# A change to a kernel

A Trainium2 kernel in Tile for eight cores. Each change is traced through the code before it is run; then its result is given, and at the end why.

## The reference

~~~python
import jax, jax.numpy as jnp
from jax import lax
import numpy as np
D_MODEL = 2048
BATCH = 1
SEQ = 512
DEPTH = 1
CHUNK = 64
MIX_WIDTH = D_MODEL
POOL_WIDTH = MIX_WIDTH // 2
POOL_WINDOWS = (2, 4, 8, 16)
POOL_GROUP = POOL_WIDTH // len(POOL_WINDOWS)
HGRN_WIDTH = MIX_WIDTH - POOL_WIDTH
HGRN_HEAD_DIM = 128
HGRN_HEADS = HGRN_WIDTH // HGRN_HEAD_DIM
IN_WIDTH = POOL_WIDTH + 4 * HGRN_WIDTH
D_FF = 4 * D_MODEL
EPS = 1e-6
kernel_name = "hybrid_pool_hgrn2_sandwich_block"
def rmsnorm(x, w):
    xf = x.astype(jnp.float32)
    r = xf * lax.rsqrt(jnp.mean(xf * xf, axis=-1, keepdims=True) + EPS)
    return (r * w.astype(jnp.float32)).astype(x.dtype)
def pool_mixer(u, pool_w, pool_b, pool_scale):
    B, S, _ = u.shape
    uf = u.astype(jnp.float32)
    c = jnp.cumsum(uf, axis=1)
    pos = jnp.arange(S)
    outs = []
    for j, w in enumerate(POOL_WINDOWS):
        sl = slice(j * POOL_GROUP, (j + 1) * POOL_GROUP)
        cj = c[..., sl]
        shifted = jnp.pad(cj, ((0, 0), (w, 0), (0, 0)))[:, :S]
        cnt = jnp.minimum(pos + 1, w).astype(jnp.float32)[None, :, None]
        dj = ((cj - shifted) / cnt - uf[..., sl]).astype(u.dtype)
        outs.append(dj @ pool_w[j] + pool_b[j])
    return jnp.concatenate(outs, axis=-1) * pool_scale
def hgrn2_chunk_scan(q, k, v, logf):
    B, S, H, Dk = q.shape
    Dv = v.shape[-1]
    N = S // CHUNK
    def to_chunks(a):
        return a.reshape(B, N, CHUNK, H, a.shape[-1]).transpose(1, 0, 3, 2, 4)
    causal = jnp.tril(jnp.ones((CHUNK, CHUNK), dtype=bool))[None, None, :, :, None]
    def step(state, inp):
        q_c, k_c, v_c, g_c = inp
        b = jnp.cumsum(g_c, axis=2)
        o_inter = jnp.einsum('bhtd,bhde->bhte', q_c * jnp.exp(b), state)
        diff = b[:, :, :, None, :] - b[:, :, None, :, :]
        decay = jnp.exp(jnp.where(causal, diff, -jnp.inf))
        scores = jnp.einsum('bhtd,bhsd,bhtsd->bhts', q_c, k_c, decay)
        o_intra = jnp.einsum('bhts,bhse->bhte', scores, v_c)
        b_last = b[:, :, -1:, :]
        new_state = jnp.exp(b_last[:, :, 0, :])[..., None] * state + jnp.einsum(
            'bhsd,bhse->bhde', k_c * jnp.exp(b_last - b), v_c)
        return new_state, o_inter + o_intra
    init = jnp.zeros((B, H, Dk, Dv), jnp.float32)
    _, o = lax.scan(step, init, (to_chunks(q), to_chunks(k), to_chunks(v), to_chunks(logf)))
    return o.transpose(1, 0, 3, 2, 4).reshape(B, S, H, Dv)
def hgrn2_mixer(q, f_pre, i, g, lb, norm_w):
    B, S, _ = q.shape
    shp = (B, S, HGRN_HEADS, HGRN_HEAD_DIM)
    qf = q.astype(jnp.float32).reshape(shp)
    vf = i.astype(jnp.float32).reshape(shp)
    sig = jax.nn.sigmoid(f_pre.astype(jnp.float32)).reshape(shp)
    lbh = lb.reshape(HGRN_HEADS, HGRN_HEAD_DIM)
    f = lbh + (1.0 - lbh) * sig
    k = (1.0 - lbh) * (1.0 - sig)
    o = hgrn2_chunk_scan(qf, k, vf, jnp.log(f))
    o = o * jax.nn.sigmoid(g.astype(jnp.float32)).reshape(shp)
    o = o * lax.rsqrt(jnp.mean(o * o, axis=-1, keepdims=True) + EPS)
    o = o * norm_w.astype(jnp.float32).reshape(HGRN_HEADS, HGRN_HEAD_DIM)
    return o.reshape(B, S, HGRN_WIDTH).astype(q.dtype)
def setup_float32(seed: int = 0) -> dict:
    key = jax.random.key(0)
    ks = jax.random.split(key, 16)
    f32 = jnp.float32
    nrm = lambda k, s, sc: jax.random.normal(k, s, f32) * sc
    gain = lambda k, s: 1.0 + 0.05 * jax.random.normal(k, s, f32)
    return {
        "x": jax.random.normal(ks[0], (BATCH, SEQ, D_MODEL), f32),
        "w_in": nrm(ks[1], (DEPTH, D_MODEL, IN_WIDTH), D_MODEL ** -0.5),
        "pool_w": nrm(ks[2], (DEPTH, len(POOL_WINDOWS), POOL_GROUP, POOL_GROUP), POOL_GROUP ** -0.5),
        "pool_b": nrm(ks[3], (DEPTH, len(POOL_WINDOWS), POOL_GROUP), 0.02),
        "pool_scale": gain(ks[4], (DEPTH, POOL_WIDTH)),
        "lb_logits": nrm(ks[5], (DEPTH + 1, HGRN_WIDTH), 0.5),
        "hgrn_norm_w": gain(ks[6], (DEPTH, HGRN_WIDTH)),
        "w_out": nrm(ks[7], (DEPTH, MIX_WIDTH, D_MODEL), MIX_WIDTH ** -0.5),
        "norm_mix_pre": gain(ks[8], (DEPTH, D_MODEL)),
        "norm_mix_post": gain(ks[9], (DEPTH, D_MODEL)),
        "norm_mlp_pre": gain(ks[10], (DEPTH, D_MODEL)),
        "norm_mlp_post": gain(ks[11], (DEPTH, D_MODEL)),
        "w_mlp_in": nrm(ks[12], (DEPTH, D_MODEL, D_FF), D_MODEL ** -0.5),
        "w_mlp_out": nrm(ks[13], (DEPTH, D_FF, D_MODEL), D_FF ** -0.5),
    }
def reference_float32(x, w_in, pool_w, pool_b, pool_scale, lb_logits, hgrn_norm_w, w_out,
              norm_mix_pre, norm_mix_post, norm_mlp_pre, norm_mlp_post,
              w_mlp_in, w_mlp_out):
    lb_all = jnp.cumsum(jax.nn.softmax(lb_logits.astype(jnp.float32), axis=0), axis=0)
    P, H4 = POOL_WIDTH, HGRN_WIDTH
    for l in range(DEPTH):
        h = rmsnorm(x, norm_mix_pre[l])
        proj = h @ w_in[l]
        u_pool = proj[..., :P]
        q = proj[..., P:P + H4]
        f_pre = proj[..., P + H4:P + 2 * H4]
        i = proj[..., P + 2 * H4:P + 3 * H4]
        g = proj[..., P + 3 * H4:P + 4 * H4]
        y_pool = pool_mixer(u_pool, pool_w[l], pool_b[l], pool_scale[l])
        y_hgrn = hgrn2_mixer(q, f_pre, i, g, lb_all[l], hgrn_norm_w[l])
        mix = jnp.concatenate([y_pool, y_hgrn], axis=-1) @ w_out[l]
        x = x + rmsnorm(mix, norm_mix_post[l])
        h = rmsnorm(x, norm_mlp_pre[l])
        ff = jnp.square(jax.nn.relu(h @ w_mlp_in[l])) @ w_mlp_out[l]
        x = x + rmsnorm(ff, norm_mlp_post[l])
    return x
_drawn_inputs = setup_float32
def setup_float32(seed=0):
    import zlib
    import numpy as np
    out = dict(_drawn_inputs(seed))
    spreads = {}
    factors = {'pool_b': 5.34}
    for name, (base, spread) in spreads.items():
        noise = np.random.default_rng([zlib.crc32(name.encode()), seed]).standard_normal(out[name].shape)
        drawn = base * np.exp(spread * noise) if base else spread * noise
        out[name] = __import__('jax').numpy.asarray(drawn.astype(out[name].dtype))
    for name, factor in factors.items():
        out[name] = (out[name] * factor).astype(out[name].dtype)
    return out
def setup_inputs():
    return {k: jnp.asarray(v).astype(jnp.bfloat16) for k, v in setup_float32(0).items()}
def reference(**inputs):
    out = reference_float32(**{k: v.astype(jnp.float32) for k, v in inputs.items()})
    return jax.tree.map(lambda v: v.astype(jnp.bfloat16), out)
~~~

## The kernel

This version passes the check below. Parts that the changes do not touch are left out, as marked.

~~~python
import numpy as np
import ml_dtypes
import concourse.bass as bass
from concourse import mybir
ALL = ("core_a", "core_b", "hbm")
GROUPS = [list(range(8))]
BF = mybir.dt.bfloat16
F32 = mybir.dt.float32
ACT = mybir.ActivationFunctionType
ALU = mybir.AluOpType
EPS = 1e-6
LN_EXP_SET = 6
def input_shard_spec():
    return {
        "x": (None, ALL, None),
        "pool_w": (None, ("core_a", "core_b"), None, "hbm"),
        "pool_b": (None, ("core_a", "core_b"), "hbm"),
        "pool_scale": (None, ALL),
        "lb_logits": (None, ALL),
        "hgrn_norm_w": (None, ALL),
        "w_out": (None, None, ALL),
        "norm_mix_post": (None, ALL),
        "norm_mlp_pre": (None, ALL),
        "norm_mlp_post": (None, ALL),
        "w_mlp_in": (None, None, ALL),
        "w_mlp_out": (None, None, ALL),
    }
def _tables():
    i = np.arange(128)
    bands = []
    for core in range(8):
        w = 2 ** (core // 2 + 1)
        d = i[None, :] - i[:, None]
        diag = ((d >= 0) & (d < w)) / w - (d == 0)
        prev = (d + 128 < w) / w
        cnt = np.minimum(i + 1, w)[None, :]
        first = ((d >= 0) & (d < w)) / cnt - (d == 0)
        bands.append(np.concatenate([diag, prev, first], axis=1))
    to = lambda a: np.asarray(a, dtype=np.float32).astype(ml_dtypes.bfloat16)
    return to(np.stack(bands))
def kernel(tc, ins, outs):
    nc = tc.nc
    v, s, g, pe = nc.vector, nc.scalar, nc.gpsimd, nc.tensor
    out = outs[0]
    band_np = _tables()
    band_d = nc.inline_tensor(band_np, name="band_table")
    pid = nc.partition_id()
    ET = mybir.EngineType
    with (
        tc.sbuf_pool(name="keep", bufs=1) as keep,
        tc.psum_pool(name="acc", bufs=5) as pacc,
        tc.psum_pool(name="pss", bufs=3) as pss,
    ):
        xrow = keep.tile([64, 2048], BF, name="xrow", tag="xrow")
        nc.scalar.dma_start(out=xrow[:], in_=ins["x"][0])
        vt0 = keep.tile([18, 128], BF, name="vt0")
        nc.scalar.dma_start(out=vt0[0:16], in_=ins["norm_mix_pre"][0].rearrange("(k p) -> k p", p=128))
        nc.scalar.add_instruction(
            mybir.InstLoadActFuncSet(name=nc.get_next_instruction_name(), act_func_set_id=LN_EXP_SET, ins=[], outs=[])
        )
        nc.scalar.dma_start(out=vt0[16:18], in_=ins["lb_logits"][:, :])
        ident_t = keep.tile([128, 128], BF, name="ident")
        ident = ident_t[:]
        g.memset(ident, 1.0)
        g.affine_select(
            out=ident, in_=ident, pattern=[[-1, 128]], compare_op=ALU.is_equal, fill=0.0, base=0, channel_multiplier=1
        )
        cons = keep.tile([128, 128], BF, name="cons")
        scr = keep.tile([1, 64], BF, name="scr")
        gates = [0]
        def gate(ap):
            n = gates[0]
            gates[0] += 1
            nc.sync.dma_start(out=scr[0:1, 4 * n : 4 * n + 4], in_=ap)
        win = keep.tile([128, 16, 640], BF, name="win", tag="win")
        wv = ins["w_in"][0].rearrange("(k p) (s c) -> p k s c", p=128, s=5)
        my = bass.ds(pid * 128, 128)
        F_, Q_, G_, U_, I_ = 0, 128, 256, 384, 512
        SEC = {F_: 2, Q_: 1, G_: 4, U_: 0, I_: 3}
        def load_win(dst, c):
            ks = slice(4 * c, 4 * c + 4)
            nc.sync.dma_start(out=win[:, ks, dst : dst + 128], in_=wv[:, ks, SEC[dst], my])
        xw = keep.tile([128, 16, 512], BF, name="xw")
        xtr = keep.tile([128, 8, 2, 64], BF, name="xtr")
        rrow = keep.tile([1, 2, 8, 64], BF, name="rrow")
        ra = [keep.tile([128, 2, 8, 256], BF, name=f"ra{h}") for h in range(2)]
        zr = [keep.tile([128, 2, 8, 256], BF, name=f"zr{h}") for h in range(2)]
        st = [keep.tile([8, 256], BF, name=f"st{h}") for h in range(2)]
        xst = [keep.tile([128, 8, 2], F32, name=f"xst{h}") for h in range(2)]
        fst = [keep.tile([128, 8, 2 if i == 3 else 1], F32, name=f"fst{i}") for i in range(4)]
        x2all = keep.tile([128, 8, 256], BF, name="x2all")
        fresh = [keep.tile([128, 8, 2, 256], BF, name=f"fresh{i}") for i in range(4)]
        xwf = xw[:].rearrange("p a b -> p (a b)")
        pair = lambda ap: ap.rearrange("p (r n t) -> p r n t", r=8, n=2)
        raf = [t[:].rearrange("p a b c -> p (a b c)") for t in ra]
        ffr = [
            [pair(raf[0]), pair(xwf[:, 0:4096]), pair(xwf[:, 4096:8192]), fresh[0][:]],
            [pair(raf[1]), fresh[1][:], fresh[2][:], fresh[3][:]],
        ]
        rd = [fresh[h][:].rearrange("p r n t -> p (r n t)")[:, 0:2048].rearrange("p (r t) -> p r t", r=8) for h in range(2)]
        fin = [zr[i // 2][:, i % 2] for i in range(4)]
        ident32 = keep.tile([128, 128], F32, name="ident32")
        v.tensor_copy(out=ident32[:], in_=ident)
        one8 = keep.tile([8, 128], BF, name="one8")
        v.memset(one8[:], 1.0)
        mean8 = keep.tile([8, 128], BF, name="mean8")
        v.memset(mean8[:], 1.0 / 2048)
        eps_t = keep.tile([128, 1], F32, name="eps_t")
        v.memset(eps_t[:], EPS)
        def rsqrt(o, i, scale):
            s.activation(o, i, ACT.Ln, bias=eps_t[0 : i.shape[0]], scale=scale)
            s.activation(o, o, ACT.Exp, scale=-0.5)
        with tc.collective(
            replica_groups=GROUPS,
            shared_outs=[t[:] for t in (xw, xtr, rrow, *ra, *zr, x2all, *st, *xst, *fst, *fresh)],
            sems=34,
        ) as cc, tc.manual_schedule(engines={ET.PE, ET.Activation, ET.DVE, ET.Pool, ET.SP}):
            sems = list(cc.sems)
            def send(dst, src, pat, kind="repeat"):
                sem = sems.pop(0)
                inc = cc.remote_dma_broadcast_einops(dst, src, remote_sem=sem, **{kind: pat})
                cc.wait_inc(sem, inc, acquire=[dst])
            with tc.sbuf_pool(name="hg", bufs=1) as hg:
                T = lambda n, dt=F32, shape=(128, 512), **k: hg.tile(list(shape), dt, name=n, **k)
                for c in range(4):
                    load_win(F_, c)
                k128 = T("k128", BF, (128, 4, 128))
                q128 = T("q128", BF, (128, 4, 128))
                k64 = T("k64", BF, (128, 4, 256))
                one = keep.tile([128, 1], BF, name="one")
                g.memset(one[:], 1.0)
                avg_t = keep.tile([128, 128], BF, name="avg_t")
                g.memset(avg_t[:], 1.0 / 128)
                avg = avg_t[:]
                for t in (k128, q128, k64):
                    g.memset(t[:], 0.0)
                g.memset(cons[:], 1.0)
                g.affine_select(
                    out=cons[:], in_=cons[:], pattern=[[1, 128]], compare_op=ALU.is_ge, fill=0.0, base=0, channel_multiplier=-1
                )
                g.affine_select(
                    out=cons[:], in_=cons[:], pattern=[[-16, 8], [0, 16]], compare_op=ALU.is_ge, fill=0.0, base=0,
                    channel_multiplier=1,
                )
                rr = T("rr", F32, (64, 1))
                junk = T("junk", BF, (64, 2048), tag="k32")
                s.activation(junk[:], xrow[:], ACT.Square, accum_out=rr[:])
                rsqrt(rr[:], rr[:], 1.0 / 2048)
                xtl = keep.tile([128, 16, 64], BF, name="xtl", tag="xtl")
                xraw = keep.tile([128, 16, 64], BF, name="xraw", tag="xraw")
                praw = pss.tile([128, 16, 64], BF, name="praw", tag="ps")
                pv0 = pss.tile([128, 18], BF, name="pv0", tag="ps")
                for k in range(16):
                    pe.transpose(praw[:, k, :], xrow[:, 128 * k : 128 * k + 128], ident[0:64, 0:64])
                    if k == 3:
                        pe.transpose(pv0[:], vt0[:], ident[0:18, 0:18])
                wpre = keep.tile([128, 18], F32, name="wpre")
                v.tensor_copy(out=wpre[:], in_=pv0[:])
                def gather_x(ks):
                    send(
                        xw[:, ks, :].rearrange("p k (r t) -> p k r t", r=8), xtl[:, ks, :], "R p k t -> S p k R t",
                    )
                XP = (slice(0, 4), slice(4, 9), slice(9, 14), slice(14, 16))
                for ks in XP:
                    v.tensor_tensor(
                        out=xtl[:, ks, :], in0=praw[:, ks, :],
                        in1=wpre[:, ks].unsqueeze(2).to_broadcast([128, ks.stop - ks.start, 64]), op=ALU.mult,
                    )
                    if ks in XP[:2]:
                        gather_x(ks)
                warm = pacc.tile([128, 512], F32, name="warm", tag="acc")
                def warm_up(n):
                    for _ in range(n):
                        pe.matmul(warm[:], k128[:, 0, :], k128[:].rearrange("p a b -> p (a b)"), start=True, stop=True)
                warm_up(3)
                prow = pss.tile([1, 64], F32, name="prow", tag="ps")
                pe.transpose(prow[:], rr[:], ident32[0:64, 0:64])
                rhl = keep.tile([1, 2, 64], BF, name="rhl")
                warm_up(4)
                v.tensor_copy(out=rhl[:, 0, :], in_=prow[:])
                v.tensor_tensor(out=rhl[:, 1, :], in0=prow[:], in1=rhl[:, 0, :], op=ALU.subtract)
                send(rrow[:], rhl[:], "R p n t -> S p n R t")
                gather_x(XP[2])
                gather_x(XP[3])
                for c in range(4):
                    s.copy(out=xraw[:, 4 * c : 4 * c + 4, :], in_=praw[:, 4 * c : 4 * c + 4, :])
                vt = keep.tile([7, 128], BF, name="vt")
                row = 0
                voff = {}
                for name, src, n in (
                    ("hnw", ins["hgrn_norm_w"][0], 1),
                    ("pb", ins["pool_b"].rearrange("a g c -> (a g c)"), 1),
                    ("ps", ins["pool_scale"][0], 1),
                    ("wpost", ins["norm_mix_post"][0], 2),
                    ("wmpre", ins["norm_mlp_pre"][0], 2),
                ):
                    nc.sync.dma_start(out=vt[row : row + n], in_=src.rearrange("(k p) -> k p", p=128))
                    voff[name] = slice(row, row + n)
                    row += n
                gate(rhl[0:1, 1, 0:4])
                for half in range(2):
                    nc.sync.dma_start(
                        out=win[:, 2 * half : 2 * half + 2, Q_ : Q_ + 128], in_=wv[:, 2 * half : 2 * half + 2, SEC[Q_], my]
                    )
                for c in range(1, 4):
                    load_win(Q_, c)
                for c in range(4):
                    load_win(U_, c)
                band = keep.tile([128, 384], BF, name="band")
                nc.sync.dma_start(out=band[:], in_=band_d[bass.ds(pid, 1)].rearrange("o p f -> (o p) f"))
                for c in range(4):
                    load_win(G_, c)
                pw = keep.tile([128, 2, 128], BF, name="pw")
                nc.sync.dma_start(out=pw[:], in_=ins["pool_w"][0, 0].rearrange("(a p) c -> p a c", p=128))
                mask = cons[:]
                for c in range(4):
                    load_win(I_, c)
                wo = keep.tile([128, 16, 256], BF, name="wo")
                wov = ins["w_out"][0].rearrange("(k p) c -> p k c", p=128)
                def load_wo(c):
                    nc.sync.dma_start(out=wo[:, 8 * c : 8 * c + 8], in_=wov[:, 8 * c : 8 * c + 8])
                k32 = T("k32", BF, (128, 4, 512), tag="k32")
                v.memset(k32[:], 0.0)
                lbl = T("lbl", F32, (128, 8))
                v.tensor_tensor(out=lbl[:, 2:3], in0=wpre[:, 16:17], in1=wpre[:, 17:18], op=ALU.max)
                v.tensor_scalar(out=lbl[:, 0:2], in0=wpre[:, 16:18], scalar1=lbl[:, 2:3], scalar2=None, op0=ALU.subtract)
                s.activation(lbl[:, 3:5], lbl[:, 0:2], ACT.Exp)
                v.tensor_tensor(out=lbl[:, 5:6], in0=lbl[:, 3:4], in1=lbl[:, 4:5], op=ALU.add)
                s.activation(lbl[:, 6:7], lbl[:, 5:6], ACT.Ln)
                lb = T("lb_", F32, (128, 1))
                v.reciprocal(out=lb[:], in_=lbl[:, 5:6])
                v.tensor_tensor(out=lb[:], in0=lb[:], in1=lbl[:, 3:4], op=ALU.mult)
                v.tensor_tensor(out=lbl[:, 7:8], in0=lbl[:, 1:2], in1=lbl[:, 6:7], op=ALU.subtract)
                ln1mlb = lbl[:, 7:8]
                def project(dst, hooks={}):
                    p = pacc.tile([128, 512], F32, name=f"p{dst}", tag="acc")
                    for k in range(16):
                        pe.matmul(p[:], win[:, k, dst : dst + 128], xw[:, k, :], start=k == 0, stop=k == 15)
                        if k in hooks:
                            hooks[k]()
                    return p
                R = T("R")
                rc = keep.tile([128, 4], F32, name="rc")
                def row_factors():
                    rps = pacc.tile([128, 512], F32, name="rps", tag="acc")
                    flat = rrow[:].rearrange("p n r t -> p n (r t)")
                    for n in range(2):
                        pe.matmul(rps[:], one8[0:1, :], flat[:, n, :], start=n == 0, stop=n == 1)
                    s.copy(out=R[:], in_=rps[:])
                def column_factors():
                    rcp = pss.tile([128, 4], F32, name="rcp", tag="ps")
                    flat = rrow[:].rearrange("p n r t -> p n (r t)")
                    for i in range(4):
                        for n in range(2):
                            pe.matmul(rcp[:, i : i + 1], flat[:, n, 128 * i : 128 * i + 128], one8[0:1, 0:1], start=n == 0, stop=n == 1)
                    s.copy(out=rc[:], in_=rcp[:])
                pf = project(F_, {8: lambda: (row_factors(), column_factors())})
                zf = T("zf", tag="zf")
                e = T("e", tag="e")
# ... lines 260 to 263 left out
                kk = T("kk", BF)
                halves = [slice(0, 256), slice(256, 512)]
                for hs in halves:
                    v.tensor_tensor(out=zf[:, hs], in0=pf[:, hs], in1=R[:, hs], op=ALU.mult)
                for hs in halves:
                    v.tensor_scalar(out=zf[:, hs], in0=zf[:, hs], scalar1=-80.0, scalar2=None, op0=ALU.max)
                for hs in halves:
                    s.activation(e[:, hs], zf[:, hs], ACT.Exp, scale=-1.0)
                for hs in halves:
                    s.activation(l1[:, hs], e[:, hs], ACT.Ln, bias=1.0)
                    s.activation(l0[:, hs], e[:, hs], ACT.Ln, bias=1.0, scale=lb[:])
                    g.tensor_tensor(out=kt[:, hs], in0=zf[:, hs], in1=l1[:, hs], op=ALU.add)
                    v.tensor_tensor(out=l0[:, hs], in0=l0[:, hs], in1=l1[:, hs], op=ALU.subtract)
                    v.tensor_tensor_scan(
                        out=b[:, hs], data0=one[:, 0:1].to_broadcast([128, 256]), data1=l0[:, hs],
                        initial=b[:, 255:256] if hs.start else 0.0, op0=ALU.mult, op1=ALU.add,
                    )
                for hs in halves:
                    s.activation(kk[:, hs], kt[:, hs], ACT.Exp, bias=ln1mlb, scale=-1.0)
                nm = T("nm", F32, (128, 4))
                v.tensor_scalar(out=nm[:], in0=b[:, 127:512:128], scalar1=-1.0, scalar2=None, op0=ALU.mult)
                pq = project(Q_)
                sg = T("sg", tag="e")
                zg = T("zg", tag="zf")
                pg = [None, None]
                def gate_mm(h, ks=range(16)):
                    if 0 in ks:
                        pg[h] = pacc.tile([128, 256], F32, name="pg", tag="acc")
                    for k in ks:
                        pe.matmul(
                            pg[h][:], win[:, k, G_ : G_ + 128], xw[:, k, 256 * h : 256 * h + 256],
                            start=k == 0, stop=k == 15,
                        )
                def gate_in(h):
                    hs = slice(256 * h, 256 * h + 256)
                    v.tensor_tensor(out=zg[:, hs], in0=pg[h][:], in1=R[:, hs], op=ALU.mult)
                    v.tensor_scalar(out=zg[:, hs], in0=zg[:, hs], scalar1=-80.0, scalar2=None, op0=ALU.max)
                def sigmoid(h):
                    hs = slice(256 * h, 256 * h + 256)
                    s.activation(sg[:, hs], zg[:, hs], ACT.Exp, scale=-1.0)
                    s.activation(sg[:, hs], sg[:, hs], ACT.Ln, bias=1.0)
                    s.activation(sg[:, hs], sg[:, hs], ACT.Exp, scale=-1.0)
# ... lines 306 to 308 left out
                def project_nat(h, sec, cs_=range(4)):
                    if 0 in cs_:
                        ui[h, sec] = pacc.tile([128, 2, 128], F32, name="ui", tag="acc")
                    for c in cs_:
                        for k in range(4 * c, 4 * c + 4):
                            for j in range(2):
                                t0 = 256 * h + 128 * j
                                pe.matmul(
                                    ui[h, sec][:, j, :], xw[:, k, t0 : t0 + 128], win[:, k, sec : sec + 128],
                                    start=k == 0 and j == 0, stop=k == 15, skip_group_check=True,
                                )
                def scale_nat(h, sec, eng):
                    dst = uv[:, int(sec == I_), 2 * h : 2 * h + 2, :]
                    if eng is v:
                        v.tensor_tensor(
                            out=dst, in0=ui[h, sec][:],
                            in1=rc[:, 2 * h : 2 * h + 2].unsqueeze(2).to_broadcast([128, 2, 128]), op=ALU.mult,
                        )
                    else:
                        for j in range(2):
                            s.mul(out=dst[:, j, :], in_=ui[h, sec][:, j, :], mul=rc[:, 2 * h + j : 2 * h + j + 1])
                project_nat(0, U_)
                gate_mm(0, range(0, 7))
                og, sq, ds_, rn, ys, pn, po, pd, pps = ([None, None] for _ in range(9))
                def pool(h):
                    pd[h] = pss.tile([128, 256], F32, name="pd", tag="ps")
                    for j in range(2):
                        t = 2 * h + j
                        o = pd[h][:, 128 * j : 128 * j + 128]
                        pe.matmul(o, un[:, t, :], band[:, 0:128] if t else band[:, 256:384], start=True, stop=t == 0)
                        if t:
                            pe.matmul(o, un[:, t - 1, :], band[:, 128:256], start=False, stop=True)
                    ds_[h] = T("ds_", BF, (128, 256), bufs=2)
                    if h:
                        v.tensor_copy(out=ds_[h][:], in_=pd[h][:])
                    else:
                        s.copy(out=ds_[h][:], in_=pd[h][:])
                    if h:
                        send_pool(h)
                def send_pool(h):
                    send(rd[h], ds_[h][:], "R p t -> S p R t")
                def pool_mix(h):
                    pp = pss.tile([128, 256], F32, name="pp", tag="ps")
                    for a in range(2):
                        pe.matmul(pp[:], pw[:, a, :], rd[h][:, bass.ds(pid // 2 * 2 + a, 1), :], start=a == 0, stop=a == 1)
                    pps[h] = T("pps", BF, (128, 256), bufs=2)
                    v.tensor_scalar(out=pps[h][:], in0=pp[:], scalar1=pbias, scalar2=pscale, op0=ALU.add, op1=ALU.mult)
                    send(ra[h][:, 0], pps[h][:], "R p t -> S p R t")
                dd, ex, ql = {}, {}, {}
                def diff(L):
                    n, c = 512 // L, (7 if L == 16 else L // 2 - 1)
                    bv = b[:].rearrange("p (n l) -> p n l", l=L)
                    dd[L] = T(f"d{L}", F32, (128, n, L), tag="d16" if L == 16 else "dl", bufs=1 if L == 16 else 2)
                    (g if L == 16 else v).tensor_tensor(out=dd[L][:], in0=bv, in1=bv[:, :, c : c + 1].to_broadcast([128, n, L]), op=ALU.subtract)
                def exps(L):
                    n, hl, d = 512 // L, L // 2, dd[L]
                    ex[L] = T(f"ex{L}", BF, (128, n, L), tag="ex", bufs=3)
                    s.activation(ex[L][:, :, 0:hl], d[:, :, 0:hl], ACT.Exp, scale=-1.0)
                    s.activation(ex[L][:, :, hl:L], d[:, :, hl:L], ACT.Exp)
                def keys(L):
# ... lines 369 to 373 left out
                    per = 128 // L
                    kz = (k64 if L == 64 else k32)[:].rearrange("p t (a b) -> p t a b", b=L)
                    kz = kz[:, :, 0 : per * per : per + 1, 0:hl]
                    g.tensor_tensor(
# ... lines 378 to 382 left out
                def queries(L):
                    n, hl = 512 // L, L // 2
                    qv = q[:].rearrange("p (n l) -> p n l", l=L)[:, :, hl:L]
                    if L == 128:
                        v.tensor_tensor(out=q128[:, :, 64:128], in0=qv, in1=ex[L][:, :, hl:L], op=ALU.mult)
                        return
                    ql[L] = T(f"ql{L}", BF, (128, n, hl))
                    v.tensor_tensor(out=ql[L][:], in0=qv, in1=ex[L][:, :, hl:L], op=ALU.mult)
# ... lines 391 to 427 left out
                def far_exps(h):
                    o, c_ = 256 * h, slice(256 + 128 * h, 384 + 128 * h)
                    s.activation(ek[:, c_], b[:, o : o + 128], ACT.Exp, bias=b[:, o + 127 : o + 128], scale=-1.0)
                    s.activation(eq[:, c_], b[:, o + 128 : o + 256], ACT.Exp, bias=nm[:, 2 * h : 2 * h + 1])
                def far(h):
                    o, c_ = 256 * h, slice(256 + 128 * h, 384 + 128 * h)
                    g.tensor_tensor(out=k256[:, h, :], in0=kk[:, o : o + 128], in1=ek[:, c_], op=ALU.mult)
                    v.tensor_tensor(out=q256[:, h, :], in0=q[:, o + 128 : o + 256], in1=eq[:, c_], op=ALU.mult)
                def far_half():
                    s.activation(ek[:, 0:256], b[:, 0:256], ACT.Exp, bias=b[:, 255:256], scale=-1.0)
                    s.activation(eq[:, 0:256], b[:, 256:512], ACT.Exp, bias=nm[:, 1:2])
                    g.tensor_tensor(out=k512[:], in0=kk[:, 0:256], in1=ek[:, 0:256], op=ALU.mult)
                    v.tensor_tensor(out=q512[:], in0=q[:, 256:512], in1=eq[:, 0:256], op=ALU.mult)
                far_exps(0)
                far(0)
                pv = pss.tile([128, 32], BF, name="pv", tag="ps")
                pe.transpose(pv[:, 0:7], vt[:], ident[0:7, 0:7])
                vc = keep.tile([128, 7], F32, name="vc")
                v.tensor_copy(out=vc[:], in_=pv[:, 0:7])
                hnw, pbias, pscale, wpost, wmpre = (
                    vc[:, voff[n]] for n in ("hnw", "pb", "ps", "wpost", "wmpre")
                )
                sc = pacc.tile([128, 4, 128], F32, name="sc", tag="acc")
                sb = pacc.tile([128, 4, 128], F32, name="sb", tag="acc")
                for t in range(4):
                    pe.matmul(sc[:, t, :], k128[:, t, :], q128[:, t, :], start=True, stop=False)
                    for a in range(2):
                        pe.matmul(
                            sc[:, t, 64 * a + 32 : 64 * a + 64], k64[:, t, 128 * a : 128 * a + 128],
                            ql[64][:, 2 * t + a, :], start=False, stop=False,
                        )
                    for a in range(4):
                        pe.matmul(
                            sc[:, t, 32 * a + 16 : 32 * a + 32], k32[:, t, 128 * a : 128 * a + 128],
                            ql[32][:, 4 * t + a, :], start=False, stop=a == 3,
# ... lines 463 to 467 left out
                for t in range(4):
                    pe.matmul(sb[:, t, :], kb[:, 128 * t : 128 * t + 128], qb[:, 128 * t : 128 * t + 128], start=True, stop=True)
                sbs = T("sbs", BF, (128, 4, 128))
                v.tensor_tensor(out=sbs[:], in0=sb[:], in1=mask.unsqueeze(1).to_broadcast([128, 4, 128]), op=ALU.mult)
                s2s = T("s2s", BF, (128, 2, 128))
                def far_scores(h):
                    s2 = pss.tile([128, 128], F32, name="s2", tag="ps")
                    pe.matmul(s2[:], k256[:, h, :], q256[:, h, :], start=True, stop=True)
                    if h:
                        v.tensor_copy(out=s2s[:, h, :], in_=s2[:])
                    else:
                        s.copy(out=s2s[:, h, :], in_=s2[:])
                far_scores(0)
                project_nat(0, I_, (2, 3))
# ... lines 482 to 486 left out
                w12 = keep.tile([128, 2], F32, name="w12")
                g.tensor_tensor(out=w12[:], in0=wpost, in1=wmpre, op=ALU.mult)
                far_exps(1)
                PIECES = [(slice(0, 128), slice(128, 256)), (slice(0, 256),)]
                def attend(h):
                    po[h] = pss.tile([128, 256], F32, name="po", tag="ps")
                    for j in range(2):
# ... lines 494 to 500 left out
                        for n, (l, r) in enumerate(terms):
                            pe.matmul(o, l, r, start=n == 0, stop=n == len(terms) - 1)
                    og[h] = T("og", F32, (128, 256), bufs=2)
                    v.tensor_tensor(out=og[h][:], in0=po[h][:], in1=sg[:, 256 * h : 256 * h + 256], op=ALU.mult)
                    sq[h] = T("sq", BF, (128, 256), bufs=2)
                    s.activation(sq[h][:], og[h][:], ACT.Square)
                def norm(h):
                    pn[h] = pss.tile([128, 256], F32, name="pn", tag="ps")
                    pe.matmul(pn[h][:], avg, sq[h][:], start=True, stop=True)
                    rn[h] = T("rn", F32, (128, 256), bufs=2)
                    rsqrt(rn[h][:], pn[h][:], 1.0)
                    ys[h] = T("ys", BF, (128, 256), bufs=2)
                    for t_ in PIECES[h]:
                        v.scalar_tensor_tensor(out=ys[h][:, t_], in0=og[h][:, t_], scalar=hnw, in1=rn[h][:, t_], op0=ALU.mult, op1=ALU.mult)
                        send(ra[h][:, 1, :, t_], ys[h][:, t_], "R p t -> S p R t")
                w1v = ins["w_mlp_in"][0].rearrange("(r m p) c -> p m r c", p=128, m=2)
                w1a = keep.tile([128, 2, 8, 512], BF, name="w1a", tag="w1a")
                w1b = keep.tile([128, 2, 8, 512], BF, name="w1b", tag="win")
                def load_w1(gr, pieces):
                    for i in pieces:
                        m, r = i // 4, i % 4
                        nc.sync.dma_start(
                            out=(w1a, w1b)[gr][:, m, 2 * r : 2 * r + 2],
                            in_=w1v[:, m, 2 * r : 2 * r + 2, 512 * gr : 512 * gr + 512],
                        )
# ... lines 526 to 529 left out
                send(
                    xtr[:], xraw[:].rearrange("p (s m) t -> p s m t", s=8),
                    "R p (S o) m t -> S p (R o) m t", kind="rearrange",
                )
# ... lines 534 to 537 left out
                def far_half_scores():
                    cp = pacc.tile([128, 2, 256], F32, name="cp", tag="acc")
                    for t in range(2):
                        pe.matmul(cp[:, t, :], k512[:, 128 * t : 128 * t + 128], q512[:], start=True, stop=True)
                    v.tensor_copy(out=cs[:], in_=cp[:])
                cs = T("cs", BF, (128, 2, 256))
                xw2 = {}
                xw2_t = keep.tile([128, 2, 2, 256], F32, name="xw2_t", tag="xrow")
                def scaled_x(h):
                    xw2[h] = xw2_t[:, h]
                    for m in range(2):
                        g.tensor_scalar(
                            out=xw2[h][:, m, :].rearrange("p (r t) -> p r t", r=4), in0=xtr[:, 4 * h : 4 * h + 4, m, :],
                            scalar1=wmpre[:, m : m + 1], scalar2=None, op0=ALU.mult,
                        )
                scaled_x(0)
                pm, sqm, sts = {}, {}, {}
                def outproj(h, src, parts, first=False, last=False):
                    if first:
                        pm[h] = [pacc.tile([128, 256], F32, name=f"pm{i}", tag="acc") for i in range(2)]
                        sqm[h] = keep.tile([128, 2, 256], BF, name="sqm")
                    for i, t_ in parts:
                        for k in range(8):
                            pe.matmul(
                                pm[h][i][:, t_], wo[:, 8 * src + k, 128 * i : 128 * i + 128], ra[h][:, src, k, t_],
                                start=first and k == 0, stop=last and k == 7, skip_group_check=True,
                            )
                    if last:
                        s.activation(sqm[h][:, i, :], pm[h][i][:], ACT.Square)
                full = slice(0, 256)
                def stat(h):
                    pst = pss.tile([1, 256], F32, name="pst", tag="ps")
                    for m in range(2):
                        pe.matmul(pst[:], one[:, 0:1], sqm[h][:, m, :], start=m == 0, stop=m == 1)
                    sts[h] = keep.tile([1, 256], BF, name="sts")
                    v.tensor_copy(out=sts[h][:], in_=pst[:])
                    send(st[h][:], sts[h][:], "R p t -> S (R p) t")
# ... lines 575 to 584 left out
                tt_t = keep.tile([128, 2, 2, 256], F32, name="tt_t", tag="tt")
                def residual(h):
                    pr = pss.tile([128, 256], F32, name="pr", tag="ps")
                    pe.matmul(pr[:], mean8[:], st[h][:], start=True, stop=True)
                    r1 = keep.tile([128, 256], F32, name="r1")
                    rsqrt(r1[:], pr[:], 1.0)
                    x2t[h] = keep.tile([128, 4, 256], BF, name=f"x2t{h}", tag="xraw" if h else "xtl")
                    zs[h] = keep.tile([128, 2, 256], BF, name="zs", tag="zs")
                    tt[h] = tt_t[:, h]
                    for m in range(2):
                        ts_ = PIECES[h] if m == 0 else PIECES[1]
                        for t_ in ts_:
                            v.tensor_tensor(out=tt[h][:, m, t_], in0=pm[h][m][:, t_], in1=r1[:, t_], op=ALU.mult)
# ... lines 598 to 603 left out
                def skip(h):
                    for m in range(2):
                        v.scalar_tensor_tensor(
                            out=x2t[h][:, m, :].rearrange("p (r t) -> p r t", r=4),
                            in0=tt[h][:, m, :].rearrange("p (r t) -> p r t", r=4), scalar=wpost[:, m : m + 1],
                            in1=xtr[:, 4 * h : 4 * h + 4, m, :], op0=ALU.mult, op1=ALU.add,
                        )
# ... lines 611 to 625 left out
                def mlp1_mm(h, gr, hooks={}):
                    ps = [(pss if (h, gr, i) == (0, 1, 1) else pacc).tile([128, 2, 256], F32, name=f"m1_{i}", tag="ps" if (h, gr, i) == (0, 1, 1) else "acc") for i in range(2)]
                    w = (w1a, w1b)[gr]
                    for m in range(2):
                        for t_ in PIECES[1 if gr or m else h]:
                            for r in range(8):
                                for n in range(4):
                                    pe.matmul(
                                        ps[n // 2][:, n % 2, t_], w[:, m, r, 128 * n : 128 * n + 128], zr[h][:, m, r, t_],
                                        start=m == 0 and r == 0 and n % 2 == 0 and t_.start == 0, stop=m == 1 and r == 7,
                                        skip_group_check=True,
                                    )
                                kx = 8 * m + r
                                if kx in hooks and t_.stop == 256:
                                    hooks[kx]()
                    return ps
                def norm1():
                    norm(1)
                    skip(0)
                def pool1():
                    pool_mix(1)
                    gate(ys[1][0:1, 0:4])
                    load_w1(1, range(8))
                def mix1():
                    for m in range(2):
                        outproj(1, 0, [(m, full)], last=True)
                m1_00 = mlp1_mm(0, 0, {
                    2: norm1, 8: pool1, 13: lambda: outproj(1, 1, [(0, full), (1, full)], first=True),
                    14: mix1, 15: lambda: stat(1),
                })
            with tc.sbuf_pool(name="late", bufs=1) as late:
                L_ = lambda n, dt=F32, shape=(128, 256), **k: late.tile(list(shape), dt, name=n, **k)
                w2v = ins["w_mlp_out"][0].rearrange("(r n p) c -> p r n c", p=128, r=8)
                w2a = L_("w2a", BF, (128, 4, 8, 256))
                w2b = keep.tile([128, 4, 8, 256], BF, name="w2b", tag="w1a")
# ... lines 661 to 665 left out
                def rows_a(h):
                    ss[h] = L_("ss", F32, (128, 2), bufs=2)
                    for j in range(2):
                        px = pss.tile([128, 256], BF, name="px", tag="ps")
                        for m in range(2):
                            pe.transpose(px[:, 128 * m : 128 * m + 128], x2t[h][:, m, 128 * j : 128 * j + 128], ident)
                        v.tensor_copy(out=x2[:, 2 * h + j, :], in_=px[:])
                        jk = L_("jk", BF, (128, 256), bufs=2)
# ... lines 674 to 679 left out
                def rows_b(h):
                    sl = slice(2 * h, 2 * h + 2)
                    sm = L_("sm", F32, (128, 2), bufs=2)
                    v.tensor_reduce(out=sm[:], in_=xst[h][:].rearrange("p r f -> p f r"), axis=mybir.AxisListType.X, op=ALU.add)
                    v.tensor_scalar(out=sm[:], in0=sm[:], scalar1=1.0 / 2048, scalar2=EPS, op0=ALU.mult, op1=ALU.add)
                    v.reciprocal(out=a2[:, sl], in_=sm[:])
                    v.tensor_scalar(out=a2s[:, sl], in0=a2[:, sl], scalar1=2048.0**-0.5, scalar2=None, op0=ALU.mult)
                fs, ffs = {}, {}
                def mlp1_out(h, gr, ps):
                    for i in range(2):
                        rl_ = L_("relu", BF, (128, 2, 256), bufs=2)
                        s.activation(rl_[:], ps[i][:], ACT.Relu)
                        fs[h, gr, i] = L_("fs", BF, (128, 2, 256), bufs=2)
                        v.tensor_tensor(out=fs[h, gr, i][:], in0=rl_[:], in1=rl_[:], op=ALU.mult)
# ... lines 694 to 700 left out
                def mlp1(h, gr, hooks={}):
                    mlp1_out(h, gr, mlp1_mm(h, gr, hooks))
                mlp1_out(0, 0, m1_00)
                def res1():
                    residual(1)
                    skip(1)
                    gate(zs[1][0:1, 1, 0:4])
                mlp1(0, 1, {5: res1, 8: lambda: rows_a(0)})
                nc.sync.dma_start(out=rw_mlp[:], in_=ins["norm_mlp_post"][:, :].to_broadcast([128, 256]))
                gate(fs[0, 0, 1][0:1, 0, 0:4])
                for r in range(4):
                    nc.sync.dma_start(out=w2a[:, r], in_=w2v[:, :, r, :])
                rows_b(0)
                mlp1(1, 0, {3: lambda: rows_a(1)})
# ... lines 715 to 718 left out
                def write_out(i, r0, r1, queue):
                    queue.dma_start(
                        out=out[0, 128 * i : 128 * i + 128, 256 * r0 : 256 * r1].rearrange("p (r c) -> p r c", c=256),
                        in_=fin[i][:, r0:r1],
                    )
                def mlp2_mm(i, cols):
                    h, j = i // 2, i % 2
                    p2 = pacc.tile([128, 256], F32, name="p2", tag="acc")[:, cols]
                    for n in range(8):
                        for r in range(8):
                            pe.matmul(
                                p2, ffr[h][n // 2][:, r, n % 2, 128 * j : 128 * j + 128],
                                (w2a if n < 4 else w2b)[:, n % 4, r, cols],
                                start=n == 0 and r == 0, stop=n == 7 and r == 7,
                            )
                    return p2
                def square_sum(i, p2, acc):
                    jk = L_("jk", BF, (128, 256), bufs=2)
                    s.activation(jk[:, 0 : p2.shape[1]], p2, ACT.Square, scale=a2s[:, i : i + 1], accum_out=acc)
                def factor(i):
                    co = L_("co", F32, (128, 1), bufs=2)
                    v.tensor_reduce(out=co[:], in_=fst[i][:].rearrange("p r f -> p (r f)"), axis=mybir.AxisListType.X, op=ALU.add)
                    rsqrt(co[:], co[:], 1.0)
                    return co
# ... lines 743 to 780 left out
~~~

## The check

Each version is built for the chip and then run in the instruction-level simulator with its race detector on. The run must end, and the outputs must be finite and agree with the reference within bounds. A version can fail by a data race, a semaphore race, a deadlock, NaN or inf, wrong values, a read of memory that it has not written, or a refusal by the build. The simulator fills memory that was never written with NaN and refuses most reads of bytes that still belong to an earlier tile. Tile gives a tile its slot at its first write; tiles of one tag take their slots in the order in which the code first writes them, while other ready work may be reordered; a deadlock over slots is found when the kernel is built.

## Change 1, to the kernel above

~~~diff
--- before.py
+++ after.py
@@ -53,12 +53,12 @@
     ):
         xrow = keep.tile([64, 2048], BF, name="xrow", tag="xrow")
         nc.scalar.dma_start(out=xrow[:], in_=ins["x"][0])
-        vt0 = keep.tile([18, 128], BF, name="vt0")
-        nc.scalar.dma_start(out=vt0[0:16], in_=ins["norm_mix_pre"][0].rearrange("(k p) -> k p", p=128))
+        vt0 = keep.tile([16, 128], BF, name="vt0")
+        nc.scalar.dma_start(out=vt0[:], in_=ins["norm_mix_pre"][0].rearrange("(k p) -> k p", p=128))
         nc.scalar.add_instruction(
             mybir.InstLoadActFuncSet(name=nc.get_next_instruction_name(), act_func_set_id=LN_EXP_SET, ins=[], outs=[])
         )
-        nc.scalar.dma_start(out=vt0[16:18], in_=ins["lb_logits"][:, :])
+        lb2 = keep.tile([2, 128], BF, name="lb2")
         ident_t = keep.tile([128, 128], BF, name="ident")
         ident = ident_t[:]
         g.memset(ident, 1.0)
@@ -148,13 +148,14 @@
                 rsqrt(rr[:], rr[:], 1.0 / 2048)
                 xtl = keep.tile([128, 16, 64], BF, name="xtl", tag="xtl")
                 xraw = keep.tile([128, 16, 64], BF, name="xraw", tag="xraw")
-                praw = pss.tile([128, 16, 64], BF, name="praw", tag="ps")
-                pv0 = pss.tile([128, 18], BF, name="pv0", tag="ps")
+                prs = [pss.tile([128, n, 64], BF, name="praw", tag="ps") for n in (4, 12)]
+                praw = lambda ks: prs[0][:, ks] if ks.stop <= 4 else prs[1][:, ks.start - 4 : ks.stop - 4]
+                pv0 = pss.tile([128, 16], BF, name="pv0", tag="ps")
                 for k in range(16):
-                    pe.transpose(praw[:, k, :], xrow[:, 128 * k : 128 * k + 128], ident[0:64, 0:64])
+                    pe.transpose(praw(slice(k, k + 1))[:, 0], xrow[:, 128 * k : 128 * k + 128], ident[0:64, 0:64])
                     if k == 3:
-                        pe.transpose(pv0[:], vt0[:], ident[0:18, 0:18])
-                wpre = keep.tile([128, 18], F32, name="wpre")
+                        pe.transpose(pv0[:], vt0[:], ident[0:16, 0:16])
+                wpre = keep.tile([128, 16], F32, name="wpre")
                 v.tensor_copy(out=wpre[:], in_=pv0[:])
                 def gather_x(ks):
                     send(
@@ -163,7 +164,7 @@
                 XP = (slice(0, 4), slice(4, 9), slice(9, 14), slice(14, 16))
                 for ks in XP:
                     v.tensor_tensor(
-                        out=xtl[:, ks, :], in0=praw[:, ks, :],
+                        out=xtl[:, ks, :], in0=praw(ks),
                         in1=wpre[:, ks].unsqueeze(2).to_broadcast([128, ks.stop - ks.start, 64]), op=ALU.mult,
                     )
                     if ks in XP[:2]:
@@ -177,13 +178,16 @@
                 pe.transpose(prow[:], rr[:], ident32[0:64, 0:64])
                 rhl = keep.tile([1, 2, 64], BF, name="rhl")
                 warm_up(4)
+                plb = pss.tile([128, 2], BF, name="plb", tag="ps")
+                pe.transpose(plb[:], lb2[:], ident[0:2, 0:2])
+                lbv = T("lbv", F32, (128, 2))
                 v.tensor_copy(out=rhl[:, 0, :], in_=prow[:])
                 v.tensor_tensor(out=rhl[:, 1, :], in0=prow[:], in1=rhl[:, 0, :], op=ALU.subtract)
                 send(rrow[:], rhl[:], "R p n t -> S p n R t")
                 gather_x(XP[2])
                 gather_x(XP[3])
                 for c in range(4):
-                    s.copy(out=xraw[:, 4 * c : 4 * c + 4, :], in_=praw[:, 4 * c : 4 * c + 4, :])
+                    s.copy(out=xraw[:, 4 * c : 4 * c + 4, :], in_=praw(slice(4 * c, 4 * c + 4)))
                 vt = keep.tile([7, 128], BF, name="vt")
                 row = 0
                 voff = {}
@@ -197,6 +201,7 @@
                     nc.sync.dma_start(out=vt[row : row + n], in_=src.rearrange("(k p) -> k p", p=128))
                     voff[name] = slice(row, row + n)
                     row += n
+                nc.sync.dma_start(out=lb2[:], in_=ins["lb_logits"][:, :])
                 gate(rhl[0:1, 1, 0:4])
                 for half in range(2):
                     nc.sync.dma_start(
@@ -222,8 +227,9 @@
                 k32 = T("k32", BF, (128, 4, 512), tag="k32")
                 v.memset(k32[:], 0.0)
                 lbl = T("lbl", F32, (128, 8))
-                v.tensor_tensor(out=lbl[:, 2:3], in0=wpre[:, 16:17], in1=wpre[:, 17:18], op=ALU.max)
-                v.tensor_scalar(out=lbl[:, 0:2], in0=wpre[:, 16:18], scalar1=lbl[:, 2:3], scalar2=None, op0=ALU.subtract)
+                v.tensor_copy(out=lbv[:], in_=plb[:])
+                v.tensor_tensor(out=lbl[:, 2:3], in0=lbv[:, 0:1], in1=lbv[:, 1:2], op=ALU.max)
+                v.tensor_scalar(out=lbl[:, 0:2], in0=lbv[:], scalar1=lbl[:, 2:3], scalar2=None, op0=ALU.subtract)
                 s.activation(lbl[:, 3:5], lbl[:, 0:2], ACT.Exp)
                 v.tensor_tensor(out=lbl[:, 5:6], in0=lbl[:, 3:4], in1=lbl[:, 4:5], op=ALU.add)
                 s.activation(lbl[:, 6:7], lbl[:, 5:6], ACT.Ln)
~~~

### Trace

1. The diff, in order.
 - Hunk 1: `vt0` shrinks from 18 to 16 rows. The scalar-queue DMA of `lb_logits` into `vt0[16:18]` is removed, and `lb2` of [2, 128] BF is declared with no write.
 - Hunk 2: the single `praw` becomes `prs`, two `pss` tiles of 4 and 12 blocks under tag "ps", with a lambda `praw`. `pv0` and `wpre` shrink to 16 columns.
 - Hunk 3: the `xtl` multiply reads `praw(ks)`.
 - Hunk 4: `plb` [128, 2] BF, tag "ps", is added. So are a transpose of `lb2` into it and an F32 tile `lbv`. The `xraw` copies use the lambda.
 - Hunk 5: `nc.sync.dma_start(out=lb2[:], ...)` is added after the `vt` loads and before `gate(rhl...)`.
 - Hunk 6: `lbv` is copied from `plb`, and the two lower-bound operations read `lbv` in place of `wpre[:, 16:18]`.

2. Indices of the split. For k = 0, `praw(slice(0,1))[:, 0]` is `prs[0]` block 0. For k = 3 it is `prs[0]` block 3. For k = 4, stop 5 exceeds 4, giving `prs[1]` block 0, and k = 15 gives block 11. The XP pieces are (0,4) in `prs[0]`, then (4,9), (9,14), (14,16) as blocks 0:5, 5:10, 10:12 of `prs[1]`. The copies for c = 0..3 are `prs[0]` 0:4, then `prs[1]` 0:4, 4:8, 8:12. No slice crosses the two tiles. Bytes per partition are 4·64·2 = 512 and 12·64·2 = 1536, each inside one 2 KiB bank. The indexing is sound.

3. Slots of tag "ps", three buffers. First writes come in the order `prs[0]`, `pv0` or `prs[1]` (k = 3 writes `pv0` before k = 4 writes `prs[1]`), then `prow`, then `plb`. So three slots are full when `prow` is first written. Could `prow` wait for ever? `pv0` is read only by `v.tensor_copy(out=wpre[:], in_=pv0[:])`, which needs only the k = 3 transpose, so that slot comes free early and `prow` can take it.

4. `plb` then needs another slot. `prs[0]` is last read by the XP[0] multiply and by the scalar copy for c = 0. That copy stands after `plb`'s transpose in the code, but on the Activation engine. Ahead of it there are the Square and `rsqrt(rr)`, neither of which needs `prow` or `plb`, and its input comes from transposes already issued. So `prs[0]` is released without PE having to pass `plb`. Alternatively `prow`'s slot is released by the two `rhl` operations on DVE, which stand before the `plb` copy. There is no slot cycle, and the later `rcp` finds slots as these drain.

5. The two logits rows. `wpre` now has 16 columns, and the printed later uses of columns 16 and 17 are both replaced by `lbv`. `lbv` is written by `v.tensor_copy(out=lbv[:], in_=plb[:])` directly ahead of its readers, so DVE's RAW order is tracked. That copy has one PSUM input and an SBUF output, which the engine may use. `plb` is written by `pe.transpose(plb[:], lb2[:], ident[0:2, 0:2])`: input [2, 128], output [128, 2], BF to BF, two elements per partition. The Trainium skill's PSUM page says 2-byte transposes write pairs as one 4-byte word, and two elements form one full pair. Shapes and operands are legal.

6. Who writes `lb2` before that transpose? Searching the printed lines in order: the declaration writes nothing, and the old scalar DMA of the logits is gone. The next mention is the transpose, after `warm_up(4)`. The only write is `nc.sync.dma_start(out=lb2[:], in_=ins["lb_logits"][:, :])`, which stands later: after `send(rrow...)`, `gather_x(XP[2])`, `gather_x(XP[3])`, the four `xraw` copies and the `vt` loop.

7. Could the load still land first because SP runs independently of PE? Tile derives dependencies from the order in which accesses are traced. The transpose is traced first, so it has no earlier writer of `lb2` and gets no RAW wait. The later DMA is recorded as a write after that read, so it is held behind the transpose. The load therefore cannot supply the data on any schedule that keeps the tracked order. The `ident` operand and `vt0` are other tiles and put nothing into `lb2`.

8. What is read? `lb2` is its own `keep` tile under its own tag, with no earlier contents. Its slot is to be given at its first write, and none has been made at the transpose. Whether the builder objects to the unplaced read or the simulator meets never-written bytes, the access itself is a read of memory not yet written. If the NaN bytes were let through, they would run via `plb`, `lbv` and `lbl` into `lb` and `ln1mlb`, hence into the decays and the output; the read comes before all of that.

9. Remaining places. The SP queue: the `lb2` load is held until the transpose has read, then `gate` waits for `rhl`. PE and DVE need nothing from SP to get there, so no hang follows. `vt0[:]` is fully written by its 16-row DMA, and `ident[0:16, 0:16]` matches it. The left-out lines do not stand between the `lb2` declaration and its load.

10. Weighing. The split of `praw`, the slot rotation and the operand rules hold. The read of `lb2` ahead of its only write is certain on every schedule and comes near the kernel's start. The forecast is an uninitialised read; a build-time objection or deadlock over the unplaced tile is the lesser alternative, and NaN is only a consequence.

Verdict before the run: it reads memory that it has not written, or goes out of bounds (chance of passing: 3 in 100).

### Result

The version produced NaN or inf.

~~~text
concourse.bass_interp.WorkerFailure: Worker process crashed during simulation: 1 (exit code 1), 2 (exit code 1), 3 (exit code 1), 5 (exit code 1), 6 (exit code 1), 7 (exit code 1)
Worker 1 raised bass_rust.NonfiniteError: plb_223 has 256 nan elements, 100%
(The other workers' errors are in this exception's `raised`, and on stderr.)
~~~

## Trying a fix

Steps 6 to 8 found it: `plb_223` has 128·2 = 256 elements, all NaN, since its transpose reads `lb2` ahead of the only load. The repair must trace that transpose after the load; moving it keeps the logits on the sync queue, in place behind the `vt` rows.

~~~diff
--- before.py
+++ after.py
@@ -179,6 +179,4 @@
                 rhl = keep.tile([1, 2, 64], BF, name="rhl")
                 warm_up(4)
-                plb = pss.tile([128, 2], BF, name="plb", tag="ps")
-                pe.transpose(plb[:], lb2[:], ident[0:2, 0:2])
                 lbv = T("lbv", F32, (128, 2))
                 v.tensor_copy(out=rhl[:, 0, :], in_=prow[:])
@@ -203,4 +201,6 @@
                     row += n
                 nc.sync.dma_start(out=lb2[:], in_=ins["lb_logits"][:, :])
+                plb = pss.tile([128, 2], BF, name="plb", tag="ps")
+                pe.transpose(plb[:], lb2[:], ident[0:2, 0:2])
                 gate(rhl[0:1, 1, 0:4])
                 for half in range(2):
~~~

The transpose now has the load as its earlier writer and waits for it. No tile is added, and `plb` still stands between `prow` and `rcp` in tag "ps". PE newly waits on SP, but the load stands before `gate(rhl...)`, and what `rhl` needs from PE is issued before the transpose, so no cycle closes. The remaining risk is a second fault, in the split of `praw` or in a left-out line, that the NaN hid; it looks small. Chance of passing: 91 in 100.

The patched version passed the check.

The pass confirms that tracing the transpose behind the load supplies `plb` with written data; the patched version was not run on a chip. It cures the fault and keeps the split of `praw` and the sync-queue load. PE, in order, now holds `project(F_, ...)` behind a load queued after the `vt` rows. The transpose could also stand directly ahead of the `lbv` copy.

## Why change 1 failed

Tile takes dependencies from traced order: a read waits for writes traced before it, and a write traced later waits for the read. The rule rests on Tile's record of accesses, and the printed order and the check's NaN fill decide the rest. Before the change, the logits load into `vt0[16:18]` stood ahead of `pe.transpose(pv0[:], vt0[:], ...)`, so that read had its writer.

On a chip (not run) the code shows harm: the transpose would take leftover SBUF bytes into `lb` and `ln1mlb`, with correct values only by accident.

The trace in hindsight. The forecast had the cause right, and steps 6 and 7, which decide the case, hold. The verdict named the wrong kind of failure: the unwritten read was let through and the run was reported as NaN, which step 10 had set aside as only a consequence.

The result settles two doubts left open in steps 8 and 10: the build did not refuse the read and no slot deadlock arose. The unwritten bytes showed at once, as NaN in `plb` itself, before `lbv` or `lbl`. The patched version keeps the `praw` split and the order of the "ps" tiles, so steps 2 to 4 agree with a simulator pass; that settles nothing about the chip.

To carry over. When a change moves a load in the code or gives its data a new tile, find the first traced read of that tile and check that the load stands before it in the code. A load placed later becomes a write after that read, however early its queue could run.
